# Hybrid recurrent and state-space block with a product-key expert layer

A Trainium2 kernel in Tile, and a series of changes to it. Each change is traced through the code, then its result is given.

The kernel runs two token passes through a gated-recurrent mixer and a state-space mixer, merges them, and sends the result to a product-key expert layer. For the pass of width 384, `experts` first walks 24 groups of 16 tokens: VectorE builds one-hot tiles, TensorE multiplies them, ScalarE empties the banks into `gt`, and a DMA stores each group in `g_d`. Beside and after these groups, `ahead` computes the Gelu scores of blocks 0 to 43 and puts the first nine into `self.keep[0]` and the others into the DRAM tile `s_d`. A final loop over 128 blocks takes its scores from there or computes them afresh, and accumulates into the `po` banks, while GpSimd gathers rows for the other pass through `bg`, as it does through `tick` in the groups. Generated semaphores order data and slot reuse; `paced` and `behind` only add scheduling order.

## The inputs

The reference program's inputs, by name, type and shape:

~~~text
x_prompt: float32 [1, 512, 1024]
x_sample: float32 [8, 16, 1024]
c_prompt: float32 [1, 1024]
c_sample: float32 [8, 1024]
state_hgrn: float32 [1, 8, 8, 128, 128]
state_ssm: float32 [1, 8, 32, 64, 128]
state_conv: float32 [1, 8, 3, 3072]
w_ada: float32 [1, 1024, 6144]
b_ada: float32 [1, 6144]
norm1_w: float32 [1, 1024]
w_in: float32 [1, 1024, 11296]
hgrn_lower_bounds: float32 [2, 1024]
hgrn_norm_w: float32 [1, 1024]
conv_w: float32 [1, 4, 3072]
conv_b: float32 [1, 3072]
dt_bias: float32 [1, 32]
a_log: float32 [1, 32]
ssm_d: float32 [1, 32]
ssm_norm_w: float32 [1, 2048]
w_branch_a: float32 [1, 1024, 1024]
w_branch_b: float32 [1, 2048, 1024]
w_out: float32 [1, 1024, 1024]
norm2_w: float32 [1, 1024]
peer_wq: float32 [1, 1024, 2048]
peer_keys1: float32 [1, 8, 128, 128]
peer_keys2: float32 [1, 8, 128, 128]
peer_u: float32 [1, 16384, 1024]
peer_v: float32 [1, 16384, 1024]
final_norm_w: float32 [1024]
~~~

## The kernel

This version passes the check below. Parts that the changes do not touch are left out, as marked.

~~~python
import numpy as np
import concourse.bass as bass
import concourse.bacc as bacc
import concourse.tile as tile
from concourse import mybir
from concourse.bass_utils import run_bass_kernel_spmd
from contextlib import ExitStack
F32 = mybir.dt.float32
F32R = mybir.dt.float32r
I32 = mybir.dt.int32
U32 = mybir.dt.uint32
BF16 = mybir.dt.bfloat16
AF = mybir.ActivationFunctionType
OP = mybir.AluOpType
PSUM = bass.MemoryType.PSUM
P = 128
D = 1024
KD = D // P
NB = 9
LEVELS = (64, 32, 16, 8, 4, 2, 1)
EPS = 1e-6
C_ID = 0
C_LV = C_ID + 128
C_CP = C_LV + 7 * 128
C_CS = C_CP + 128
C_BM = C_CS + 128
C_SM = C_BM + 8
C_IO = C_SM + 6 * P
C_END = C_IO + 16
# ... lines 30 to 45 left out
def colblocks(w, n):
    k, c = w.shape
    return np.ascontiguousarray(w.reshape(k // P, P, c // n, n).transpose(2, 1, 0, 3))
def pcol(v):
    return v.reshape(-1, P).T
# ... lines 51 to 92 left out
OUTS = {
# ... lines 94 to 101 left out
def collect(r):
    y = r["y"]
    yp = np.concatenate([y[0:1], y[2:5]], axis=0).reshape(1, 512, D)
    ys = y[1].reshape(8, 16, D)
    hp = r["hg_p"][None, None]
    sp = r["ssm_p"].reshape(4, P, 8, 64).transpose(0, 2, 3, 1).reshape(1, 1, 32, 64, P)
    cp, cs = (r[n].transpose(2, 3, 1, 0).reshape(1, -1, 3, 3072) for n in ("conv_p", "conv_s"))
    hs = r["hg_s"].transpose(2, 0, 1, 3)[None]
    ss = r["ssm_s"].reshape(4, 8, P, 8, 64).transpose(1, 0, 3, 4, 2).reshape(1, 8, 32, 64, P)
    c = np.ascontiguousarray
    return (c(yp), c(ys), c(hp), c(sp), c(cp), c(hs), c(ss), c(cs))
LATE = 0
GA = 4
GG = 3
GS = 0
L2 = 10
L3 = 0
UB = 6
VR = 3
UU = 3
RB = 4
RV = 4
NZ = 3
LAG = 1
LD1 = 3
R_GLA = 4
R_MRG = 1.75
R_WQ = 2
R_TOP = 8
R_G = 3
MB = 1
LEAD = 4
KQ = 1
AHEAD = 44
COVER = 5
SPARE = 7, 6, 5
PJ = 3
LASTB = 4
WA = 0.25
STP = 2
VB = 1
KS = 9
KD_Q = 0
EV = 0, 0
HG = 2, 1, 1
HB = 8
RQ = 1
ZA, ZB = 0, 3
L4 = 3, 3, 4, 4
RS = 28, 28, 20, 4
NR1, NH1 = 5, 4
ENDB = 6
NRAW, NHL = 4, 2
def build(nc, i, o, dbg=None):
    with tile.TileContext(nc, schedule_with_timeline_sim=True) as tc, ExitStack() as ctx:
        Kernel(nc, tc, ctx, i, o).run()
class Pass:
    def __init__(self, name, x, tiles, c0):
        self.name, self.x, self.c0 = name, x, c0
        self.nt = len(tiles)
        self.W = self.nt * P
        self.np = sum(t is not None for t in tiles)
        self.PW = self.np * P
        self.tiles = tiles
        self.sample = None in tiles
class Kernel:
    def __init__(self, nc, tc, ctx, I, O):
        self.nc, self.tc, self.ctx, self.I, self.O = nc, tc, ctx, I, O
        self.V, self.A, self.G, self.PE = nc.vector, nc.scalar, nc.gpsimd, nc.tensor
        self.todo, self.tokens, self.rows, self.acc = [], [], [], 0.0
        self.quad = []
        self.ga = None
        self.ring = lambda: self.rw.tile([P, D], F32, name="row", bufs=RB)
        self.psx = None
    def pool(self, name, bufs=1, **k):
        if "space" not in k or k["space"] == PSUM:
            k["reuse_waits"] = "tile"
        return self.tc.tile_pool(name=name, bufs=bufs, **k)
    def banks(self, **tags):
        if self.psx is not None:
            self.psx.close()
        self.psx = ExitStack()
        self.ps = {n: (self.psx.enter_context(self.pool("ps_" + n, space=PSUM)), b) for n, b in tags.items()}
        self.bk = "sm"
    def bank(self, tag=None):
        tag = tag or self.bk
        pool, n = self.ps[tag]
        return pool.tile([P, 512], F32, name=tag, bufs=n)
    def pj(self):
        return self.bank("pj")
    def bg(self, n, lead, pin=False):
        for _ in range(n):
            if self.tokens and self.ga:
                t = self.tokens.pop(0)
                self.rows.append((self.token_v, t, 0, self.gather(self.I["v"], self.eT[:, t:t + 1], self.ring if t < 64 else self.rv, pin)))
            elif self.todo:
                f, src, t, s = self.todo.pop(0)
                self.rows.append((f, t, s, self.gather(src, self.eidx[:, t, s:s + 1], self.ring, pin)))
            behind = 4 if self.ga else lead
            while len(self.rows) > (behind if self.todo or self.tokens else 0):
                f, *a = self.rows.pop(0)
                f(*a, pin)
    def drain(self):
        while self.rows:
            f, *a = self.rows.pop(0)
            f(*a, False)
    def paced(self, ins, pin):
        if pin:
            self.tc.keep_in_program_order(ins)
    def behind(self, ins, other):
        self.tc.add_manual_dep(ins.ins, other.ins.name, mybir.DependencyInfo(mybir.DependencyClass.NoSync, mybir.DependencyReason.DATA), reason="order")
    def tick(self, n):
        self.acc += n
        k = int(self.acc)
        self.acc -= k
        self.bg(k, LD1, True)
    def lo(self, out, raw, hi):
        self.V.tensor_tensor(out, raw, hi.bitcast(F32), OP.subtract)
    def wsplit(self, src, n=1024):
        wp = self.wp
        raw = wp.tile([P, 1024], F32, name="raw", bufs=self.nraw)
        hi = wp.tile([P, 1024], F32R, name="whi", bufs=self.nhl)
        lo = wp.tile([P, 1024], F32R, name="wlo", bufs=self.nhl)
        self.nc.sync.dma_start(raw[:, :n], src.rearrange("p k c -> p (k c)"))
        self.A.activation(hi[:, :n], raw[:, :n], AF.Copy)
        self.lo(lo[:, :n], raw[:, :n], hi[:, :n])
        return hi[:, :n], lo[:, :n]
    def mm3(self, ps, w, m, xs, k0=0, start=True, stop=True):
        wh, wl = w
        xh, xl = xs
        W = xh.shape[2]
        nk = wh.shape[1] // m
        q = 0
        for k in range(nk):
            for a, b in ((wh, xl), (wh, xh), (wl, xh)):
                self.PE.matmul(ps[:m, :W], a[:, k * m:(k + 1) * m], b[:, k0 + k, :], start=start and q == 0, stop=stop and q == 3 * nk - 1)
                q += 1
    def proj(self, src, xs):
        w = self.wsplit(src)
        ps = self.pj()
        self.mm3(ps, w, P, xs)
        return ps[:, :xs[0].shape[2]]
    def proj32(self, src, x):
        raw = self.wp.tile([P, 1024], F32, name="raw", bufs=self.nraw)
        self.nc.sync.dma_start(raw, src.rearrange("p k c -> p (k c)"))
        ps = self.pj()
        W = x.shape[2]
        for k in range(KD):
            self.PE.matmul(ps[:, :W], raw[:, k * P:(k + 1) * P], x[:, k, :], start=k == 0, stop=k == KD - 1)
        return ps[:, :W]
    def mproj(self, p, src):
        return self.proj(src, p.H) if p.h32 is None else self.proj32(src, p.h32)
    def projs(self, src, passes):
        if passes[0].h32 is not None:
            return [self.proj32(src, p.h32) for p in passes]
        w = self.wsplit(src)
        out = []
        for p in passes:
            ps = self.pj()
            self.mm3(ps, w, P, p.H)
            out.append(ps[:, :p.W])
        self.step()
        return out
    def step(self):
        next(self.cond, None)
    def rsq(self, out, ps, scale):
        self.A.activation(out, ps, AF.Ln, bias=self.eps[:, :1], scale=scale)
        self.A.activation(out, out, AF.Exp, scale=-0.5)
    def colsum(self, sqs):
        ps = self.bank()
        W = sqs[0].shape[1]
        for q, sq in enumerate(sqs):
            self.PE.matmul(ps[:, :W], self.ones, sq, start=q == 0, stop=q == len(sqs) - 1)
        return ps[:, :W]
    def transposes(self, srcs, evac):
        for c0 in range(0, len(srcs), 4):
            part = srcs[c0:c0 + 4]
            ps = self.bank()
            for q, src in enumerate(part):
                self.PE.transpose(ps[:, q * P:(q + 1) * P], src, self.ident)
            evac(c0, len(part), ps[:, :len(part) * P])
    def run(self):
        nc, I, V, A, ctx = self.nc, self.I, self.V, self.A, self.ctx
# ... lines 285 to 288 left out
        con = self.con = cst.tile([P, C_END], F32, name="con")
        self.ident = con[:, C_ID:C_ID + P]
        cols = self.cols = cst.tile([P, O_END], F32, name="cols")
        nc.gpsimd.dma_start(cols, I["cols"])
        self.ones = cst.tile([P, P], F32, name="ones")
        V.memset(self.ones, 1.0)
        self.eps = cst.tile([P, 1], F32, name="eps")
        V.memset(self.eps, EPS)
        self.mod = cst.tile([P, 48, NB], F32, name="mod")
        self.cs = cst.tile([P, KD, 32], F32, name="cs")
        self.a1 = cst.tile([P, KD, NB], F32, name="a1")
        self.a2 = cst.tile([P, KD, NB], F32, name="a2")
        self.chist = cst.tile([P, 24, 3], F32, name="chist")
        self.x2d = self.dram.tile([5, P, D], F32, name="x2d")
        self.g2d = self.dram.tile([NB, KD, P], F32, name="g2d")
        self.g_d = self.dram.tile([24, P, P * 16], F32, name="g_d")
        self.s_c = self.dram.tile([8, P, P], F32, name="s_c")
        self.h_c = self.dram.tile([4, P, 512], F32, name="h_c")
        self.SPT = (0, 1)
        self.eidx = self.sx.tile([P, 2, P], I32, name="eidx")
        self.eT = self.sx.tile([P, P], I32, name="eT")
        self.gws = self.sx.tile([P, 2, P], F32, name="gws")
        self.h2t = self.sx.tile([P, 2, D], F32, name="h2t")
        p, q = Pass("A", I["xA"], (0, None), 0), Pass("B", I["xB"], (1, 2, 3), 2 * P)
        self.passes = (p, q)
        self.spill = {n: self.dram.tile(list(sh), F32, name="sp_" + n) for n, sh in (("kq", (8, P, 4, q.W)), ("v", (4, P, 3, 256)))}
        for t in self.passes:
            t.h32 = None
            t.o_sp = self.dram.tile([8, P, t.W], F32, name="o_sp" + t.name)
            t.y_sp = self.dram.tile([16, P, t.W], F32, name="y_sp" + t.name)
            t.g_sp = self.dram.tile([16, P, t.W], F32, name="g_sp" + t.name)
# ... lines 320 to 325 left out
        for t in (p, q):
            t.H = [self.ha.tile([P, KD, t.W], F32R, name="h" + c + t.name) for c in "hl"]
        self.hf_d = self.dram.tile([KD, P, q.W], F32, name="hf_d")
# ... lines 329 to 348 left out
        q.h32 = hb.enter_context(self.pool("hb")).tile([P, KD, q.W], F32, name="h32")
# ... lines 350 to 364 left out
        def more(n):
            for _ in range(min(n, len(late))):
                self.gate(self.passes[1:], sp, late.pop(0))
        more(LATE)
# ... lines 369 to 375 left out
        ef = kp.tile([P, P], F32, name="ef", bufs=1)
# ... lines 377 to 383 left out
        for g in range(4):
            self.bk = "sm"
            for _ in range(2 * (HG + (0,))[g]):
                self.hgrn_out(q, gp, heads.pop(0))
            if not heads and g < 3:
                gx.close()
                px = gx.enter_context(self.pool("pxB", side="right"))
# ... lines 391 to 411 left out
        self.keep = [kx.enter_context(self.pool("keep")).tile([P, KS, q.W], F32, name="keep")] if KS else None
# ... lines 413 to 421 left out
    def ada_in(self, xp):
        ct = xp.tile([P, KD, 32], F32, name="ct")
        self.nc.sync.dma_start(ct, self.I["cT"])
        self.A.activation(self.cs, ct, AF.Sigmoid)
        self.V.tensor_mul(self.cs, self.cs, ct)
    def ada(self, st):
        nc, PE = self.nc, self.PE
        ps = self.bank("ad")
        for k in range(KD):
            for qh in range(2):
                w = self.wp.tile([P, 1024], F32, name="raw", bufs=self.nraw)
# ... lines 433 to 437 left out
        sbt = self.wp.tile([P, 1024], F32, name="raw", bufs=self.nraw)[:, :512]
# ... lines 439 to 446 left out
    def ada_rest(self):
        for st in (1, 2):
            yield from self.ada(st)
        self.modw(self.a2, 32, O_N2)
        while True:
            yield
    def modw(self, out, j0, ocol):
        self.V.scalar_tensor_tensor(out, self.mod[:, j0:j0 + KD, :], 1.0, self.cols[:, ocol:ocol + KD, None].to_broadcast([P, KD, NB]), OP.add, OP.mult)
    def modulate(self, p, t1, x, rs, aw, sj, k):
        V, mod = self.V, self.mod
        PW = p.PW
        if x is not None:
            V.tensor_mul(t1, x, rs)
        V.tensor_scalar(t1[:, :PW], t1[:, :PW], aw[:, k, 0:1], mod[:, sj + k, 0:1], OP.mult, OP.add)
        if p.sample:
            ts = t1[:, PW:].rearrange("p (b t) -> p b t", t=16)
            V.tensor_tensor(ts, ts, aw[:, k, 1:9, None].to_broadcast([P, 8, 16]), OP.mult)
            V.tensor_tensor(ts, ts, mod[:, sj + k, 1:9, None].to_broadcast([P, 8, 16]), OP.add)
    def first_norm(self, p, xp):
        nc, A = self.nc, self.A
        x = p.xn = xp.tile([P, KD, p.W], F32, name="x" + p.name)
# ... lines 468 to 470 left out
        for k in range(KD):
            sq = xp.tile([P, p.W], F32, name="sq" + p.name, bufs=4)
            A.activation(sq, x[:, k, :], AF.Square)
            sqs.append(sq)
        rs = xp.tile([P, p.W], F32, name="rs" + p.name)
        self.rsq(rs, self.colsum(sqs), 1.0 / D)
        self.V.tensor_tensor(x, x, rs[:, None, :].to_broadcast([P, KD, p.W]), OP.mult)
    def first_mod(self, p, xp):
        hh, hl = p.H
        for k in range(KD):
            t1 = p.xn[:, k, :]
            self.modulate(p, t1, None, None, self.a1, 0, k)
            if not p.sample:
                self.nc.sync.dma_start(self.hf_d[k], t1)
            self.A.activation(hh[:, k, :], t1, AF.Copy)
            self.lo(hl[:, k, :], t1, hh[:, k, :])
    def lower_bounds(self):
        V, A, cols = self.V, self.A, self.cols
        lb = self.lb = self.cst.tile([P, 2, 8], F32, name="lb")
        e01 = self.cst.tile([P, 2, 8], F32, name="e01")
        mx = self.cst.tile([P, 8], F32, name="mx")
# ... lines 492 to 500 left out
    def smask(self, p):
        return self.con[:, C_SM + (0 if p.sample else 3 * P):][:, :p.W]
    def hgrn_in(self, md):
        nc, I, V, A, PE, lb, (p, q) = self.nc, self.I, self.V, self.A, self.PE, self.lb, self.passes
        with self.pool("gpA") as gp:
            tg = lambda w: lambda name, bufs=2, shape=None: gp.tile(shape or [P, w.W], F32, name=name + w.name, bufs=bufs)
            ta, tb = tg(p), tg(q)
            for hpair in range(4):
                vsb = ta("vsb", 2, [P, 2, 256]), tb("vsb", VB, [P, 3, 256])
# ... lines 510 to 547 left out
    def hgrn_out(self, p, gp, h):
        t_ = lambda name, bufs=2, shape=None: gp.tile(shape or [P, p.W], F32, name=name, bufs=bufs)
        kq, vh = t_("kq", KQ, [P, 4, p.W]), t_("vh", 2, [P, p.nt, P])
        dq = (self.nc.sync, self.nc.scalar, self.nc.gpsimd)[KD_Q]
        dq.dma_start(kq, self.spill["kq"][h])
        dq.dma_start(vh, self.spill["v"][h // 2, :, :, (h % 2) * P:(h % 2 + 1) * P])
        self.hgrn_head(p, t_, h, kq, vh)
# ... lines 555 to 637 left out
    def steps(self, p, w, md):
# ... lines 639 to 642 left out
        dtk = md.tile([P, nt, 64], F32, name="dtk" + p.name)
        wd = md.tile([P, nt, 32], F32, name="wd" + p.name)
        elast = md.tile([P, 32, n_last], F32, name="elast" + p.name)
        acd = self.dram.tile([32, W], F32, name="acd" + p.name)
        lad = self.dram.tile([32, n_last], F32, name="lad" + p.name)
        with self.pool("dtt" + p.name) as dtt:
            dtp = dtt.tile([32, 2], F32, name="dtp")
            nc.scalar.dma_start(dtp, I["dtp"])
            aneg = dtt.tile([32, 1], F32, name="aneg")
            A.activation(aneg, dtp[:, 1:2], AF.Exp)
            V.tensor_scalar(aneg, aneg, -1.0, None, OP.mult)
            dtac = dtt.tile([64, W], F32, name="dtac")
# ... lines 655 to 657 left out
            x, d_, s_ = (dtt.tile([32, W], F32, name="q%d" % q) for q in range(3))
# ... lines 659 to 674 left out
            la = dtt.tile([32, n_last], F32, name="la")
# ... lines 676 to 680 left out
            lastb = dtt.tile([P, 32, n_last], F32, name="lastb")
# ... lines 682 to 687 left out
            if p.sample:
                lsel = dtt.tile([P, 32, 8], F32, name="lsel")
# ... lines 690 to 695 left out
    def conv(self, p, mp, cb, ps, dst):
        V, A, G = self.V, self.A, self.G
        W, PW = p.W, p.PW
# ... lines 699 to 702 left out
        xp = p.mc.tile([P, PW + 3], F32, name="xp" + p.name, bufs=2)
# ... lines 704 to 708 left out
        acc = p.mc.tile([P, W], F32, name="cacc" + p.name, bufs=2)
# ... lines 710 to 713 left out
        if p.sample:
            xs = mp.tile([P, 8, 19], F32, name="xs", bufs=2)
# ... lines 716 to 723 left out
    def steps_all(self, md):
        wdt = self.wsplit(self.I["w_dt"], 256)
        for w, pool in zip(self.passes, (md, self.md)):
            self.steps(w, wdt, pool)
    def mamba_in(self, md):
        nc, I, O, (p, q) = self.nc, self.I, self.O, self.passes
        with self.pool("gtA") as sp:
            p.hist, q.hist = md.tile([P, 24, 8, 3], F32, name="hist"), None
            nc.scalar.dma_start(p.hist, I["hist"])
            p.cnv, q.cnv = md.tile([P, 24, 8, 3], F32, name="cnvA"), self.md.tile([P, 24, 1, 3], F32, name="cnvB")
            gates = list(range(16))
            def more(n):
                for _ in range(min(n, len(gates))):
                    j = gates.pop(0)
                    self.gate(self.passes if j < GS else self.passes[:1], sp, j)
# ... lines 739 to 745 left out
    def gate(self, passes, sp, j):
        for p, ps in zip(passes, self.projs(self.I["w_in"][64 + j], passes)):
            st = sp.tile([P, p.W], F32, name="stG" + p.name, bufs=2)
            self.A.activation(st, ps, AF.Sigmoid)
            self.nc.scalar.dma_start(p.g_sp[j], st)
    def mamba_out(self, p, mp, mx, g, more=None):
        nb = 2 if p.sample else MB
        bct = mx.tile([P, 2, p.W], F32, name="bct", bufs=nb)
        xT = mx.tile([P, 4, p.W], F32, name="xTg", bufs=nb)
        zt = mx.tile([P, 4, p.W], F32, name="zt", bufs=nb)
# ... lines 756 to 758 left out
        def zproj(m):
            self.A.activation(zt[:, m, :], self.mproj(p, self.I["w_in"][24 + 4 * g + m]), AF.Silu)
            self.step()
            if more is not None and m < L4[g]:
                more(1)
# ... lines 764 to 767 left out
    def mamba_group(self, p, mp, g, bct, xT, zt, nb, zproj):
# ... lines 769 to 774 left out
        btok = p.mc.tile([P, nt, P], F32, name="btok", bufs=2)
        cbm = mp.tile([P, nt, P], F32, name="cbm", bufs=2)
# ... lines 777 to 787 left out
        xt = mp.tile([P, nt, 512], F32, name="xt")
        xw = p.mc.tile([P, nt, 512], F32, name="xw", bufs=nb)
        for m in range(4):
            def evac(c0, n, ps):
                dv = dt[:, c0:c0 + n, 2 * m:2 * m + 2, None].to_broadcast([P, n, 2, 64])
                xd = xt[:, c0:c0 + n, m * P:(m + 1) * P].rearrange("p t (h q) -> p t h q", h=2)
                V.tensor_tensor(xd, ps.rearrange("p (t h q) -> p t h q", t=n, h=2), dv, OP.mult)
                wv = wd[:, c0:c0 + n, g * 8 + 2 * m:g * 8 + 2 * m + 2, None].to_broadcast([P, n, 2, 64])
                V.tensor_tensor(xw[:, c0:c0 + n, m * P:(m + 1) * P].rearrange("p t (h q) -> p t h q", h=2), xd, wv, OP.mult)
# ... lines 797 to 799 left out
        Hs = mp.tile([P, p.np + 1, 512], F32, name="Hs")
        if not first:
            nc.scalar.dma_start(Hs[:, 0, :], self.h_c[g])
        for t in range(p.np):
            ps = self.bank()
            PE.matmul(ps, btok[:, t, :], xw[:, t, :], start=True, stop=True)
            if first and t == 0:
                V.tensor_copy(Hs[:, 1, :], ps)
            else:
# ... lines 809 to 811 left out
        if p.sample:
            ct2 = mp.tile([P, 2, P], F32, name="ct2")
# ... lines 814 to 820 left out
            for b in (0, 2, 4, 6, 1, 3, 5, 7):
                H0[b] = mp.tile([P, 512], F32, name="H0", bufs=HB)
                nc.scalar.dma_start(H0[b], I["s_ssm"][g, b])
                q, r = b // 2, b % 2
                PE.matmul(pst[32 * q:32 * q + 32, :], ct2[:, r, 32 * q:32 * q + 32], H0[b], start=r == 0, stop=r == 1, skip_group_check=True)
            se, ts = mp.tile([P, 8], F32, name="se"), mp.tile([P, 512], F32, name="ts")
            A.activation(se, ac[:, p.np, :], AF.Exp)
            V.tensor_tensor(hv(ts), hv(pst), se[:, :, None].to_broadcast([P, 8, 64]), OP.mult)
        for m in range(4):
            zproj(m)
            acb = mp.tile([P, 2, W], F32, name="acb", bufs=2)
            nc.scalar.dma_start(acb, bass.AP(tensor=acd.tensor, offset=acd.offset + (g * 8 + 2 * m) * W, ap=[[0, P], [W, 2], [1, W]]))
            ws = mp.tile([P, 2, nt, P], F32, name="W", bufs=2)
# ... lines 834 to 839 left out
            if not first:
                A.activation(acb, acb, AF.Exp)
                cc = mp.tile([P, 2, W], F32, name="CC", bufs=2)
                V.tensor_tensor(cc, acb, Ct[:, None, :].to_broadcast([P, 2, W]), OP.mult)
            self.tick(RS[g] / 4 if not p.sample else 0)
            py = self.bank()
            for t in range(nt):
                if t == p.np:
                    PE.matmul(py[:, PW:W], ts[:, m * P:(m + 1) * P], self.ident, start=True, stop=False, skip_group_check=True)
                for r in range(2):
                    hs = slice(m * P + r * 64, m * P + (r + 1) * 64)
                    o_ = py[r * 64:(r + 1) * 64, t * P:(t + 1) * P]
                    if t == p.np:
                        PE.matmul(o_, xt[:, t, hs], ws[:, r, t, :], start=False, stop=True, skip_group_check=True)
                        continue
                    alone = first and t == 0
                    PE.matmul(o_, xt[:, t, hs], ws[:, r, t, :], start=True, stop=alone)
                    if not alone:
                        PE.matmul(o_, Hs[:, t, hs], cc[:, r, t * P:(t + 1) * P], start=False, stop=True)
            dc = cols[:, O_SD + 4 * g + m:O_SD + 4 * g + m + 1]
            V.scalar_tensor_tensor(xT[:, m, :], xT[:, m, :], dc, py[:, :W], OP.mult, OP.add)
            for b in ((2 * m, 2 * m + 1) if p.sample else ()):
                bm = mp.tile([P, P], F32, name="bm", bufs=2)
                V.tensor_scalar(bm, btok[:, p.np, :], con[:, C_BM + b:C_BM + b + 1], None, OP.mult)
                ps = self.bank()
                PE.matmul(ps, bm, xw[:, p.np, :], start=True, stop=True)
                V.tensor_tensor(hv(H0[b]), hv(H0[b]), el[:, :, p.np + b, None].to_broadcast([P, 8, 64]), OP.mult)
                V.tensor_add(H0[b], H0[b], ps)
                nc.scalar.dma_start(O["ssm_s"][g, b], H0[b])
        sqs = []
        for m in range(4):
            V.tensor_mul(zt[:, m, :], xT[:, m, :], zt[:, m, :])
            A.activation(xT[:, m, :], zt[:, m, :], AF.Square)
            sqs.append(xT[:, m, :])
        rs = mp.tile([P, W], F32, name="yrs")
        self.rsq(rs, self.colsum(sqs), 1.0 / 512)
# ... lines 876 to 878 left out
    def merge(self, p):
# ... lines 880 to 883 left out
        x2 = pap.tile([P, KD, W], F32, name="x2")
        sgb = sq = pap.tile([P, KD, W], F32, name="sq")
        with self.pool("eo" + p.name) as eo, self.pool("ep" + p.name) as ep:
            oh = eo.tile([P, KD, W], F32R, name="oh")
            ol = eo.tile([P, KD, W], F32R, name="ol")
            def reload(src, hi, lo, k):
                st = eo.tile([P, W], F32, name="st", bufs=3)
                (nc.sync if RQ else nc.scalar).dma_start(st, src)
                A.activation(hi[:, k, :], st, AF.Copy)
                self.lo(lo[:, k, :], st, hi[:, k, :])
# ... lines 894 to 898 left out
            yh = [w.tile([P, KD, W], F32R, name=n) for w, n in ((ep, "yh"), (eo, "oh"))]
            yl = [w.tile([P, KD, W], F32R, name=n) for w, n in ((ep, "yl"), (eo, "ol"))]
# ... lines 901 to 907 left out
            for m in range(KD):
                ps = self.pj()
                self.mm3(ps, self.wsplit(I["w_b"][m, 0]), P, (yh[0], yl[0]), stop=False)
                self.mm3(ps, self.wsplit(I["w_b"][m, 1]), P, (yh[1], yl[1]), start=False)
                V.tensor_mul(sgb[:, m, :], sgb[:, m, :], ps[:, :W])
                V.tensor_add(sgb[:, m, :], sgb[:, m, :], x2[:, m, :])
                self.tick(2 * R_MRG)
            mh = ep.tile([P, KD, W], F32R, name="yh")
            ml = ep.tile([P, KD, W], F32R, name="yl")
# ... lines 917 to 921 left out
            for m in range(KD):
# ... lines 923 to 925 left out
                if p.sample:
                    t1 = ep.tile([P, 8, 16], F32, name="st2", bufs=2)
# ... lines 928 to 931 left out
    def second_norm(self, p, x2, sq, hw, tp=None):
        nc, V, A, PE = self.nc, self.V, self.A, self.PE
        W, PW = p.W, p.PW
        if tp is None:
            tp = hw.enter_context(self.pool("h2" + p.name))
        h2 = None if p.sample else [tp.tile([P, KD, W], F32R, name="h2" + c) for c in "hl"]
        with self.pool("rp" + p.name, 2) as rp:
            rs = rp.tile([P, W], F32, name="rs2", bufs=1)
            self.rsq(rs, self.colsum([sq[:, m, :] for m in range(KD)]), 1.0 / D)
            full = (tp if p.sample else rp).tile([P, KD, W], F32, name="h2f", bufs=1)
# ... lines 942 to 951 left out
            for t in range(p.nt):
# ... lines 953 to 956 left out
                xr = rp.tile([P, D], F32, name="xr")
                self.transposes([x2[:, k, ts] for k in range(KD)], lambda c0, n, ps: A.activation(xr[:, c0 * P:(c0 + n) * P], ps, AF.Copy))
                nc.scalar.dma_start(self.x2d[t if p.sample else 2 + t], xr)
            if p.sample:
                ps = self.bank()
                PE.transpose(ps[:KD * NB, :P], self.mod[:, 40:48, :].rearrange("p k b -> p (k b)"), self.ident)
                gr = rp.tile([KD * NB, P], F32, name="gr", bufs=1)
# ... lines 964 to 966 left out
    def product_keys(self, p, h2, kp):
        nc, I, V, A, G, PE, con = self.nc, self.I, self.V, self.A, self.G, self.PE, self.con
        W, nt = p.W, p.nt
        gw = kp.tile([P, nt, P], F32, name="gw")
        sel = kp.tile([P, nt, 2, P], F32, name="sel")
        keys = self.kk.tile([P, 16, P], F32, name="keys")
        nc.scalar.dma_start(keys, I["keysT"])
        v16 = kp.tile([P, nt, 8, 2, 16], F32, name="v16")
        i16 = kp.tile([P, nt, 8, 2, 16], U32, name="i16")
        iob = kp.tile([P, 16], BF16, name="iob")
        V.tensor_copy(iob, con[:, C_IO:C_IO + 16])
        for u in range(8):
            for s in range(2):
                ps = self.proj32(I["w_q"][2 * u + s], h2) if p.sample else self.proj(I["w_q"][2 * u + s], h2)
                qT = self.kk.tile([P, W], F32, name="qT", bufs=2)
                A.activation(qT, ps, AF.Copy)
                p2 = self.bank()
                for t in range(nt):
                    PE.matmul(p2[:, t * P:(t + 1) * P], qT[:, t * P:(t + 1) * P], keys[:, 2 * u + s, :], start=True, stop=True)
                self.tick(R_WQ)
                if EV[0 if p.sample else 1]:
                    sc = self.kk.tile([P, W], F32, name="sc", bufs=2)
# ... lines 989 to 994 left out
    def choose(self, kp, t, gw, sel, v16, i16, iob):
        V, A = self.V, self.A
        v = lambda name, dt=F32, bufs=2: kp.tile([P, 8, 16], dt, name=name, bufs=bufs)
        cand = kp.tile([P, 8, 88], F32, name="cand", bufs=2)
        v1, v2 = v16[:, t, :, 0, :], v16[:, t, :, 1, :]
        for (a0, na, nb, c0) in ((0, 4, 16, 0), (4, 4, 4, 64), (8, 8, 1, 80)):
            V.tensor_tensor(cand[:, :, c0:c0 + na * nb].rearrange("p h (a b) -> p h a b", b=nb),
                            v1[:, :, a0:a0 + na, None].to_broadcast([P, 8, na, nb]),
                            v2[:, :, None, 0:nb].to_broadcast([P, 8, na, nb]), OP.add)
        sv, si = v("sv"), v("si", U32)
        for h in range(8):
            self.tick(R_TOP / 8)
            self.top16(kp, sv[:, h, :], si[:, h, :], cand[:, h, :])
        pos, m1, m2, fb, a0, a1, d = (v("f%d" % q) for q in range(7))
        t0, t1 = v("ti0", I32), v("ti1", I32)
        V.tensor_copy(pos, si)
        V.tensor_scalar(m1, pos, 64.0, None, OP.is_ge)
        V.tensor_scalar(m2, pos, 80.0, None, OP.is_ge)
        V.tensor_scalar(t0, si.bitcast(I32), 4, None, OP.logical_shift_right)
        V.tensor_scalar(t1, si.bitcast(I32), 2, None, OP.logical_shift_right)
        V.tensor_copy(a0, t0)
        V.tensor_copy(a1, t1)
        V.scalar_tensor_tensor(fb, a0, -16.0, pos, OP.mult, OP.add)
        V.scalar_tensor_tensor(d, a1, -4.0, pos, OP.mult, OP.add)
        V.copy_predicated(fb, m1.bitcast(U32), d)
        V.tensor_scalar(a1, a1, -12.0, None, OP.add)
        V.copy_predicated(a0, m1.bitcast(U32), a1)
        V.tensor_scalar(pos, pos, -72.0, None, OP.add)
        V.copy_predicated(a0, m2.bitcast(U32), pos)
        V.tensor_scalar(d, m2, -1.0, 1.0, OP.mult, OP.add)
        V.tensor_mul(fb, fb, d)
        for q, pf in ((0, a0), (1, fb)):
            pb, idb = v("pb", BF16), v("idb", BF16)
            V.tensor_copy(pb, pf)
            V.tensor_copy(idb, i16[:, t, :, q, :])
            oh = kp.tile([P, 8, 16, 16], BF16, name="ohs", bufs=1)
            V.tensor_tensor(oh, pb[:, :, :, None].to_broadcast([P, 8, 16, 16]), iob[:, None, None, :].to_broadcast([P, 8, 16, 16]), OP.is_equal)
            V.tensor_tensor(oh, oh, idb[:, :, None, :].to_broadcast([P, 8, 16, 16]), OP.mult)
            V.tensor_reduce(sel[:, t, q, :].rearrange("p (h k) -> p h k", h=8), oh, mybir.AxisListType.X, OP.add)
        ex = v("ex")
        V.tensor_tensor(ex, sv, sv[:, :, 0:1].to_broadcast([P, 8, 16]), OP.subtract)
        A.activation(ex, ex, AF.Exp)
        sm = kp.tile([P, 8], F32, name="smm", bufs=2)
        V.tensor_reduce(sm, ex, mybir.AxisListType.X, OP.add)
        V.reciprocal(sm, sm)
        V.tensor_tensor(gw[:, t, :].rearrange("p (h k) -> p h k", h=8), ex, sm[:, :, None].to_broadcast([P, 8, 16]), OP.mult)
    def top16(self, kp, val, idx, src):
        V = self.V
        n = src.shape[1]
        wk = kp.tile([P, P], F32, name="wk", bufs=2)[:, :n]
        V.max(val[:, 0:8], src)
        V.max_index(idx[:, 0:8], val[:, 0:8], src)
        V.match_replace(wk, val[:, 0:8], src, -3.0e38)
        V.max(val[:, 8:16], wk)
        V.max_index(idx[:, 8:16], val[:, 8:16], wk)
    def sparse_queue(self):
        sx = self.sr
        self.acts = [sx.tile([P, P], F32, name="act%d" % n) for n in range(2)]
        self.accs = [sx.tile([P, D], F32, name="acc%d" % n) for n in range(2)]
        for n in range(2):
            self.todo += [(self.sparse_u, self.I["u"], n, s) for s in range(P)]
        self.todo += [(self.sparse_v, self.I["v"], 1, s) for s in range(P)]
        self.tokens = [32 * j + c for c in range(32) for j in range(4)]
    def token_banks(self):
        while self.todo[0][2] == 0:
            self.bg(1, 0)
        self.drain()
        self.wz = [self.rvp.tile([P, 4, 63], F32, name="wz%d" % n, bufs=1) for n in range(NZ)]
        for z in self.wz:
            self.G.memset(z, 0.0)
        self.wT = self.rvp.tile([P, 4, 32], F32, name="wT", bufs=1)
        self.transposes([self.acts[0]], lambda c0, n, ps: self.A.activation(self.wT.rearrange("p j c -> p (j c)"), ps, AF.Copy))
        self.rv = lambda: self.rvp.tile([P, D], F32, name="rv", bufs=RV)
        self.ga = [self.bank("ga") for _ in range(2)]
    def token_v(self, t, _, r, pin):
        self.quad.append((t, r))
        if len(self.quad) < 4:
            return
        c = t % 32
        wz = self.wz[c % NZ]
        self.A.activation(wz[:, :, 31], self.wT[:, :, c], AF.Copy)
        for hf in range(2):
            for j in (3, 0, 1, 2):
                ins = self.PE.matmul(self.ga[hf][32 * j:32 * j + 32, :], wz[:, j, 31 - c:63 - c], self.quad[j][1][:, hf * 512:(hf + 1) * 512],
                                     start=c == 0, stop=c == 31, skip_group_check=True)
                self.paced(ins, hf or j < 3)
        self.quad = []
        if c == 31:
            for hf in range(2):
                self.A.activation(self.accs[0][:, hf * 512:(hf + 1) * 512], self.ga[hf], AF.Copy)
            self.ga = None
    def gather(self, src, at, ring, pin):
        r = ring()
        self.paced(self.G.indirect_dma_start(out=r, out_offset=None, in_=src, in_offset=bass.IndirectOffsetOnAxis(ap=at, axis=0)), pin)
        return r
    def sparse_u(self, n, s, r, pin):
        V, A, act = self.V, self.A, self.acts[n]
        self.paced(V.scalar_tensor_tensor(r, r, 1.0, self.h2t[:, n, :], OP.mult, OP.mult, accum_out=act[:, s:s + 1]), pin)
        if s == P - 1:
            A.activation(act, act, AF.Gelu)
            V.tensor_mul(act, act, self.gws[:, n, :])
    def sparse_v(self, n, s, r, pin):
        V, acc, w = self.V, self.accs[n], self.acts[n][:, s:s + 1]
        if s == 0:
            self.paced(V.tensor_scalar(acc, r, w, None, OP.mult), pin)
        else:
            self.paced(V.scalar_tensor_tensor(acc, r, w, acc, OP.mult, OP.add), pin)
    def experts(self, p, h2, gw, sel, choose, kw, ah, kx):
        nc, I, O, V, A, G, PE = self.nc, self.I, self.O, self.V, self.A, self.G, self.PE
# ... lines 1104 to 1106 left out
        s_d = self.dram.tile([AHEAD, P, W], F32, name="s_d")
        def usplit(sp, b, nb):
            ur = sp.tile([P, KD, P], F32, name="ur", bufs=nb)
            nc.sync.dma_start(ur, I["uT"][b])
            uh = sp.tile([P, KD, P], F32R, name="uh")
            ul = sp.tile([P, KD, P], F32R, name="ul")
            A.activation(uh, ur, AF.Copy)
            self.lo(ul, ur, uh)
            return uh, ul
        def sstep(ps, uh, ul, pin=None):
            q = 0
            for k in range(KD):
                for a, c in ((uh, h2[1]), (uh, h2[0]), (ul, h2[0])):
                    ins = PE.matmul(ps[:, :W], a[:, k, :], c[:, k, :], start=q == 0, stop=q == 3 * KD - 1)
                    if pin is not None and q == 0:
                        self.behind(ins, pin)
                    q += 1
        def ahead(b, pin=None):
            u = usplit(self.sa, b, 2)
            ps = self.pj()
            sstep(ps, *u, pin)
            if b < KS:
                A.activation(self.keep[0][:, b, :], ps[:, :W], AF.Gelu)
                return
            w = self.sa.tile([P, W], F32, name="w")
            A.activation(w, ps[:, :W], AF.Gelu)
            nc.scalar.dma_start(s_d[b], w)
        with ExitStack() as gctx:
            gb = gctx.enter_context(self.pool("gt", 2, side="right"))
            io = gb.tile([P, P], F32, name="io", bufs=1)
            G.iota(io, pattern=[[1, P]], base=0, channel_multiplier=0, allow_small_or_imprecise_dtypes=True)
            tr = gb.tile([P, 3, W], F32, name="tr", bufs=1)
            iob = io[:, None, :].to_broadcast([P, 8, P])
            last, done = None, []
            for tg in range(W // 16):
                n = len(done) + (SPARE[tg // 8] if tg % 8 == 0 else 1)
                while len(done) < min(n, AHEAD - COVER):
                    done.append(ahead(len(done), last))
                if tg % 8 == 0:
                    t = tg // 8
                    choose(t)
                    self.transposes([sel[:, t, 0, :], sel[:, t, 1, :], gw[:, t, :]],
                                    lambda c0, n, ps: A.activation(tr[:, :, t * P:(t + 1) * P], ps.rearrange("p (q t) -> p q t", q=3), AF.Copy))
                gt = gb.tile([P, P, 16], F32, name="gt")
                for th in range(2):
                    c = slice(tg * 16 + th * 8, tg * 16 + th * 8 + 8)
                    e1 = gb.tile([P, 8, P], F32, name="e1")
                    e2 = gb.tile([P, 8, P], F32, name="e2")
                    bc = lambda q: tr[:, q, c, None].to_broadcast([P, 8, P])
                    V.tensor_tensor(e1, iob, bc(0), OP.is_equal)
                    V.tensor_tensor(e2, iob, bc(1), OP.is_equal)
                    V.tensor_tensor(e2, e2, bc(2), OP.mult)
                    for tq in range(2):
                        ps = self.bank()
                        for tt in range(4):
                            last = PE.matmul(ps[:, tt * P:(tt + 1) * P], e1[:, tq * 4 + tt, :], e2[:, tq * 4 + tt, :], start=True, stop=True)
                        c0 = th * 8 + tq * 4
                        A.activation(gt[:, :, c0:c0 + 4].rearrange("p i t -> p t i"), ps.rearrange("p (t i) -> p t i", t=4), AF.Copy)
                self.tick(R_G)
                nc.scalar.dma_start(g_d[tg], gt.rearrange("p i t -> p (i t)"))
        self.bg(len(self.tokens), LD1)
        self.drain()
        kw.close()
        for b in range(len(done), AHEAD):
            ahead(b, last)
        self.psx.close()
        ah.close()
        ectx = self.ctx
# ... lines 1175 to 1178 left out
        po = [[pso.tile([P, 512], F32, name=f"po{n}{hf}") for hf in range(2)] for n in range(nt)]
        def vstep(b, vh, vl, wh, wl, tiles=range(nt)):
            for n in tiles:
                ts = slice(n * P, (n + 1) * P)
                for hf in range(2):
                    ds = slice(hf * 512, (hf + 1) * 512)
                    for q, (a, c) in enumerate(((wh, vl), (wh, vh), (wl, vh))):
                        PE.matmul(po[n][hf], a[:, ts], c[:, ds], start=b == 0 and q == 0, stop=b == P - 1 and q == 2)
        left = len(self.todo)
        self.ring = lambda: sp.tile([P, D], F32, name="row", bufs=UB)
        def vload(b):
            vr = sp.tile([P, D], F32, name="vr", bufs=VR)
            nc.sync.dma_start(vr, I["vP"][b])
            return vr
        def vsplit(vr):
            vh = sp.tile([P, D], F32R, name="vh", bufs=2 + LAG)
            vl = sp.tile([P, D], F32R, name="vl", bufs=2 + LAG)
            A.activation(vh, vr, AF.Copy)
            self.lo(vl, vr, vh)
            return vh, vl
        def gload(gm, b, n):
            return nc.sync.dma_start(gm[:, 8 * n:8 * n + 8], bass.AP(tensor=g_d.tensor, offset=g_d.offset + 8 * n * P * P * 16 + b * 16,
                                                                     ap=[[P * 16, P], [P * P * 16, 8], [1, 128]]))
        gmt = lambda: sp.tile([P, W // 16, 8 * 16], F32, name="gm", bufs=2)
        vs = {0: vload(0)}
        gn = gmt()
        for n in range(nt):
            gload(gn, 0, n)
        us = {AHEAD: usplit(sp, AHEAD, UU)}
        pend = []
        for b in range(P):
            if b % 8 == 0:
                gm = gn
            if b + 1 < P:
                vs[b + 1] = vload(b + 1)
                if b >= AHEAD:
                    us[b + 1] = usplit(sp, b + 1, UU)
            if b % 8 == 0 and b + 8 < P:
                gn = gmt()
            if b % 8 in (1, 3, 5) and b // 8 * 8 + 8 < P:
                self.paced(gload(gn, b // 8 * 8 + 8, b % 8 // 2), True)
            w = self.keep[0][:, b, :] if b < KS else sp.tile([P, W], F32, name="w")
            if b < KS:
                pass
            elif b < AHEAD:
                nc.sync.dma_start(w, s_d[b])
            else:
                ps = pss.tile([P, 512], F32, name="s")
                sstep(ps, *us.pop(b))
                A.activation(w, ps[:, :W], AF.Gelu)
            if len(pend) > LAG:
                vstep(*pend.pop(0))
            vh, vl = vsplit(vs.pop(b))
            wh = sp.tile([P, W], F32R, name="wh", bufs=2 + LAG)
            wl = sp.tile([P, W], F32R, name="wl", bufs=2 + LAG)
# ... lines 1234 to 1236 left out
            self.lo(wl, w, wh)
            pend.append((b, vh, vl, wh, wl))
            due = lambda n: int(left * (WA * min(n, AHEAD) + max(n - AHEAD, 0)) / (WA * AHEAD + P - ENDB - AHEAD))
            self.bg(due(b + 1) - due(b), LEAD, True)
            if b == P - LASTB:
                self.bg(len(self.todo) + 1, 0)
                self.final_rows(sp)
        for n in range(nt):
# ... lines 1245 to 1249 left out
    def final_rows(self, sp):
        nc, I = self.nc, self.I
        row = self.ring
        self.frow = lambda: sp.tile([P, D], F32, name="vr", bufs=VR)
        self.fss = lambda: sp.tile([P, 1], F32, name="ss", bufs=5)
# ... lines 1255 to 1260 left out
        for t in range(5):
            self.xrs.append(row())
            nc.sync.dma_start(self.xrs[t], self.x2d[t])
        for t, g in ((0, self.g2p), (1, g2s)):
# ... lines 1265 to 1267 left out
    def final(self, t, po):
        y = self.frow()
        for hf in range(2):
            hs = slice(hf * 512, (hf + 1) * 512)
            self.V.tensor_tensor(y[:, hs], po[hf], self.g2p[:, hs], OP.mult)
        self.last_norm(t, y)
    def last_norm(self, t, y):
        V, A, xr, ss = self.V, self.A, self.xrs[t], self.fss()
        V.tensor_add(y, y, xr)
        A.activation(xr, y, AF.Square, accum_out=ss)
        A.activation(ss, ss, AF.Sqrt, bias=self.eps[:, :1], scale=1.0 / D)
        V.reciprocal(ss, ss)
        V.scalar_tensor_tensor(y, y, ss[:, 0:1], self.fw, OP.mult, OP.mult)
        self.nc.sync.dma_start(self.O["y"][t], y)
def kernel(**inputs):
    arrays = arrange(inputs)
    nc = bacc.Bacc("TRN2", target_bir_lowering=False, num_devices=1)
    i = {n: nc.dram_tensor("in_" + n, a.shape, mybir.dt.from_np(a.dtype), kind="ExternalInput").ap() for n, a in arrays.items()}
    o = {n: nc.dram_tensor("out_" + n, s, F32, kind="ExternalOutput").ap() for n, s in OUTS.items()}
    build(nc, i, o)
    r = run_bass_kernel_spmd(nc, [{"in_" + n: a for n, a in arrays.items()}], core_ids=[0])
    return collect({n: r.results[0]["out_" + n] for n in OUTS})
~~~

## The check

Each version is built for the chip and then run in the instruction-level simulator with its race detector on. The run must end, and the outputs must be finite and agree with the reference within bounds. A version can fail by a data race (a PSUM bank conflict among them), a semaphore race, a deadlock, NaN or inf, wrong values, a read of memory that it has not written, or a refusal by the build. The simulator fills memory that was never written with NaN and refuses most reads of bytes that still belong to an earlier tile. Tile gives a tile its slot at its first write; tiles of one tag take their slots in the order in which the code first writes them, while other ready work may be reordered; a deadlock over slots is found when the kernel is built.

## Change 1, to the kernel above

~~~diff
--- before.py
+++ after.py
@@ -134,7 +134,6 @@
 KQ = 1
 AHEAD = 44
 COVER = 5
-SPARE = 7, 6, 5
 PJ = 3
 LASTB = 4
 WA = 0.25
@@ -1117,11 +1116,9 @@
             q = 0
             for k in range(KD):
                 for a, c in ((uh, h2[1]), (uh, h2[0]), (ul, h2[0])):
-                    ins = PE.matmul(ps[:, :W], a[:, k, :], c[:, k, :], start=q == 0, stop=q == 3 * KD - 1)
-                    if pin is not None and q == 0:
-                        self.behind(ins, pin)
+                    self.paced(PE.matmul(ps[:, :W], a[:, k, :], c[:, k, :], start=q == 0, stop=q == 3 * KD - 1), pin and q == 0)
                     q += 1
-        def ahead(b, pin=None):
+        def ahead(b, pin=False):
             u = usplit(self.sa, b, 2)
             ps = self.pj()
             sstep(ps, *u, pin)
@@ -1137,11 +1134,10 @@
             G.iota(io, pattern=[[1, P]], base=0, channel_multiplier=0, allow_small_or_imprecise_dtypes=True)
             tr = gb.tile([P, 3, W], F32, name="tr", bufs=1)
             iob = io[:, None, :].to_broadcast([P, 8, P])
-            last, done = None, []
             for tg in range(W // 16):
-                n = len(done) + (SPARE[tg // 8] if tg % 8 == 0 else 1)
-                while len(done) < min(n, AHEAD - COVER):
-                    done.append(ahead(len(done), last))
+                if tg == W // 16 - 1:
+                    for b in range(AHEAD - COVER):
+                        ahead(b)
                 if tg % 8 == 0:
                     t = tg // 8
                     choose(t)
@@ -1167,7 +1163,7 @@
         self.bg(len(self.tokens), LD1)
         self.drain()
         kw.close()
-        for b in range(len(done), AHEAD):
+        for b in range(AHEAD - COVER, AHEAD):
             ahead(b, last)
         self.psx.close()
         ah.close()
~~~

The change issues blocks 0 to 38 of `ahead` together before the last group, and passes the first matmul of the last five blocks to `paced` instead of `behind`. Two things are to be checked: whether `pin` has the intended truth value in `sstep` for `False`, `None` and `last`, and whether the kept program order lets every `pj`, `uh` and `ul` slot be freed.

`sstep` hands `pin and q == 0` to `paced`, which only tests it. `ahead(b)` passes the default `False` and the final loop's `sstep(ps, *us.pop(b))` leaves `None`, so the test is false for all 24 values of `q`. `last` is the object that `PE.matmul` returned, bound in every group before its use after the loop. The test is then true at `q == 0` alone, and five matmuls are kept, one for each of blocks 39 to 43.

Each `ahead` call writes `uh` and `ul`, reads them in 24 matmuls and empties its `pj` bank in one Gelu. What frees a block's slots therefore stands before the first write of every later block. Tiles of one tag are first written in code order, so no later block takes a slot ahead of an earlier one.

The kept matmuls stand in the order 39 to 43, after the groups and `self.drain()`. For these blocks data, slots and kept order all point forward in the code, so the code's own order satisfies their waits and no circle forms among them. Blocks 0 to 38 and 39 to 43 supply all 44 scores.

Verdict: it passes the check.

Result: the version passed the check.

## Change 2, on top of change 1

~~~diff
--- before.py
+++ after.py
@@ -1116,9 +1116,11 @@
             q = 0
             for k in range(KD):
                 for a, c in ((uh, h2[1]), (uh, h2[0]), (ul, h2[0])):
-                    self.paced(PE.matmul(ps[:, :W], a[:, k, :], c[:, k, :], start=q == 0, stop=q == 3 * KD - 1), pin and q == 0)
+                    ins = PE.matmul(ps[:, :W], a[:, k, :], c[:, k, :], start=q == 0, stop=q == 3 * KD - 1)
+                    if pin is not None and q == 0:
+                        self.behind(ins, pin)
                     q += 1
-        def ahead(b, pin=False):
+        def ahead(b, pin=None):
             u = usplit(self.sa, b, 2)
             ps = self.pj()
             sstep(ps, *u, pin)
~~~

The change has `sstep` tie the first matmul of each of the last five blocks to `last` through `behind` instead of `paced`, and makes `None` the default of `pin` in `ahead`. Two things are to be checked: whether `last` names an already issued matmul at every call of `behind`, and whether the added edges leave every `pj`, `uh` and `ul` slot able to be freed.

`behind` is still defined in the version it starts from, and it is called only under `pin is not None and q == 0`. `ahead(b)` for blocks 0 to 38 now passes `None`, and the final loop's `sstep(ps, *us.pop(b))` takes the default `None`, so neither adds an edge. `ahead(b, last)` runs after 24 groups that each bind `last` 16 times. All five edges name the same matmul, already traced: the last one-hot product of group 23.

That matmul reads `e1` and `e2` and writes a bank of its group; it needs nothing from blocks 39 to 43. A `pj` bank is given out at its first write, which is the tied matmul itself, so no bank is held while it waits. Block 39 may fill `uh` and `ul` early, but only after block 38 has, because a tag is first written in code order.

Each block's 24 matmuls and its Gelu then free its slots for a later block, and they wait on nothing of that later block. Both ends of an edge lie on TensorE, whose matmuls start in program order according to the Trainium skill's "TensorE: Matmul & The Clock Gate", so an edge without a semaphore suffices.

Verdict: it passes the check.

Result: the version passed the check.

## Change 3, on top of change 1

~~~diff
--- before.py
+++ after.py
@@ -207,8 +207,6 @@
     def paced(self, ins, pin):
         if pin:
             self.tc.keep_in_program_order(ins)
-    def behind(self, ins, other):
-        self.tc.add_manual_dep(ins.ins, other.ins.name, mybir.DependencyInfo(mybir.DependencyClass.NoSync, mybir.DependencyReason.DATA), reason="order")
     def tick(self, n):
         self.acc += n
         k = int(self.acc)
@@ -1112,7 +1110,7 @@
             A.activation(uh, ur, AF.Copy)
             self.lo(ul, ur, uh)
             return uh, ul
-        def sstep(ps, uh, ul, pin=None):
+        def sstep(ps, uh, ul, pin=False):
             q = 0
             for k in range(KD):
                 for a, c in ((uh, h2[1]), (uh, h2[0]), (ul, h2[0])):
@@ -1155,7 +1153,7 @@
                     for tq in range(2):
                         ps = self.bank()
                         for tt in range(4):
-                            last = PE.matmul(ps[:, tt * P:(tt + 1) * P], e1[:, tq * 4 + tt, :], e2[:, tq * 4 + tt, :], start=True, stop=True)
+                            PE.matmul(ps[:, tt * P:(tt + 1) * P], e1[:, tq * 4 + tt, :], e2[:, tq * 4 + tt, :], start=True, stop=True)
                         c0 = th * 8 + tq * 4
                         A.activation(gt[:, :, c0:c0 + 4].rearrange("p i t -> p t i"), ps.rearrange("p (t i) -> p t i", t=4), AF.Copy)
                 self.tick(R_G)
@@ -1164,7 +1162,7 @@
         self.drain()
         kw.close()
         for b in range(AHEAD - COVER, AHEAD):
-            ahead(b, last)
+            ahead(b, b == AHEAD - COVER)
         self.psx.close()
         ah.close()
         ectx = self.ctx
~~~

The change deletes `behind` and `last`, makes `False` the default of `pin` in `sstep`, and pins the first matmul of block `AHEAD - COVER` alone among the last five. Two things are to be checked: whether the four unpinned blocks can be scheduled freely without blocking a `pj`, `uh` or `ul` slot, and whether every block below `AHEAD` reaches `self.keep[0]` or `s_d` before it is read.

`ahead(b, b == AHEAD - COVER)` passes `True` for block 39 and `False` for 40 to 43, so `paced` keeps one matmul of these five blocks. The printed uses of `last` and `behind` are gone together. Within a call, 24 matmuls read `uh` and `ul`, and one Gelu empties the `pj` bank. Tiles of a tag are first written in code order, so block 40 cannot take a bank, `uh` or `ul` ahead of block 39. Beyond its data and its bank, the kept matmul waits on kept instructions that stand earlier, and every slot is freed by its own block. All these waits point backward in the code, and no circle forms.

Blocks 0 to 38 run when `tg` is 23 and blocks 39 to 43 after `kw.close()`, 44 in all. Blocks 0 to 8 fill the nine slices of `self.keep[0]`; blocks 9 to 43 write `s_d[9]` to `s_d[43]`.

`s_d` is written from the scalar queue and read from the sync queue. The Trainium skill's "DMA: Bandwidth & Descriptors" says only a completion semaphore orders such a pair; `s_d` is a tracked tile, so that wait is generated.

Verdict: it passes the check.

Result: the version passed the check.
